# A change to a kernel

A Trainium2 kernel in raw Bass. Each change is traced through the code before it is run; then its result is given, and at the end why.

## The inputs

From the reference program:

~~~python
D_MODEL = 1024
BATCH = 1
SEQ = 256
DEPTH = 2
CHUNK = 64
HEAD_DIM = 64
ATTN_WIDTH = D_MODEL // 2
RWKV_WIDTH = D_MODEL - ATTN_WIDTH
N_Q_HEADS = ATTN_WIDTH // HEAD_DIM
N_KV_HEADS = 2
GQA_GROUP = N_Q_HEADS // N_KV_HEADS
KV_WIDTH = N_KV_HEADS * HEAD_DIM
WINDOW = 128
WINDOW_CHUNKS = WINDOW // CHUNK
N_RWKV_HEADS = RWKV_WIDTH // HEAD_DIM
DECAY_LORA = max(32, int(round(1.8 * D_MODEL ** 0.5 / 32)) * 32)
AAA_LORA = max(32, int(round(1.8 * D_MODEL ** 0.5 / 32)) * 32)
GATE_LORA = max(32, int(round(0.6 * D_MODEL ** 0.8 / 32)) * 32)
RWKV_LNX_EPS = 64e-5
PEER_HEADS = 8
PEER_TOPK = 16
N_SUBKEYS = 128
N_EXPERTS = N_SUBKEYS * N_SUBKEYS
PEER_HALF = 128
PEER_TOKEN_BLOCK = 128
PLE_DIM = 256
NORM_EPS = 1e-6
NEG_INF = -1e30
OFF_Q = 0
OFF_K = OFF_Q + ATTN_WIDTH
OFF_V = OFF_K + KV_WIDTH
OFF_RWKV = OFF_V + KV_WIDTH
RWKV_IN = 3 * RWKV_WIDTH + DECAY_LORA + AAA_LORA + GATE_LORA
IN_WIDTH = OFF_RWKV + RWKV_IN
kernel_name = "hybrid_swa_rwkv7_peer_block"
~~~

The reference program's inputs, by name, type and shape:

~~~text
x: float32 [1, 256, 1024]
p: float32 [2, 1, 256, 256]
norm_mix: float32 [2, 1024]
w_in: float32 [2, 1024, 2592]
b_in: float32 [2, 2592]
attn_sinks: float32 [2, 8]
attn_out_norm: float32 [2, 512]
rwkv_mu: float32 [2, 1824]
rwkv_w0: float32 [2, 512]
rwkv_w_up: float32 [2, 64, 512]
rwkv_a0: float32 [2, 512]
rwkv_a_up: float32 [2, 64, 512]
rwkv_g_up: float32 [2, 160, 512]
rwkv_k_k: float32 [2, 512]
rwkv_k_a: float32 [2, 512]
rwkv_r_k: float32 [2, 8, 64]
rwkv_lnx_w: float32 [2, 512]
rwkv_lnx_b: float32 [2, 512]
w_out: float32 [2, 1024, 1024]
norm_ffn: float32 [2, 1024]
peer_wq: float32 [2, 1024, 2048]
peer_keys: float32 [2, 2, 128, 128]
peer_u: float32 [2, 16384, 1024]
peer_v: float32 [2, 16384, 1024]
norm_ple: float32 [2, 1024]
ple_proj: float32 [2, 256, 1024]
ple_gate: float32 [2, 1024, 1024]
norm_final: float32 [1024]
~~~

## The kernel

This version passes the check below. Parts that the changes do not touch are left out, as marked.

~~~python
from contextlib import ExitStack
import numpy as np
import concourse.bass as bass
from concourse import mybir
F32 = mybir.dt.float32
F32R = mybir.dt.float32r
BF16 = mybir.dt.bfloat16
U32 = mybir.dt.uint32
ALU = mybir.AluOpType
ACT = mybir.ActivationFunctionType
AX = mybir.AxisListType
P = 128
DEPTH, SEQ, D = 2, 256, 1024
TB = SEQ // P
KT = D // P
CHUNK, HD, NH, NKV = 64, 64, 8, 2
NCHUNK = SEQ // CHUNK
EPS, LNX_EPS = 1e-6, 64e-5
EXP_MINUS_HALF = float(np.exp(-0.5))
SLOPES = [float(2.0 ** (-8.0 * (h + 1) / NH)) for h in range(NH)]
RW_TILES, IN_TILES = 15, 21
QKV_TILES, T_K, T_V = 6, 4, 5
T_LORA, T_GATE = 12, 13
# ... lines 24 to 43 left out
DVE_U, DVE_V, DVE_ALL = HELD - POOL_U, 2 * NSUB - HELD, N_ALL - POOL_ALL
C_UV, C_VV = HELD, 3 * HELD
C_GMIX, C_GFFN, C_GPLE, C_BIN, C_MU = 0, 8, 16, 24, 45
C_W0, C_A0, C_KK, C_KA, C_RK, C_LNW, C_LNB, C_AN, C_SINK, C_KEYS = 60, 64, 68, 72, 76, 80, 84, 88, 92, 100
NVEC = C_KEYS + 2 * NSUB
# ... lines 49 to 55 stand in the diff
def spreads_after(e):
    if e < A_LOOP + 4:
        return [e // 2 - A_LOOP // 2] if e in (A_LOOP, A_LOOP + 2) else []
    i, j = divmod(e - A_LOOP - 4, 4)
    g = 6 * i + 2 + 3 * j // 2
    return [g, g + 1] if j % 2 else [g]
def half(c):
    return slice(64 * c, 64 * c + 64)
def side(h, c):
# ... lines 65 to 70 stand in the diff
    order = []
    for i in range(4):
        order += [(4 * g + i, 0), (4 * g + 4 + i, 1)]
    for i in range(4):
        order += [(4 * g + i, 1), (4 * g + 4 + i, 0)]
    return order
class Tile:
    def __init__(self, layer, slab, half, count, low, by_pool):
        self.layer, self.slab, self.half, self.count, self.low, self.by_pool = layer, slab, half, count, low, by_pool
# ... lines 80 to 85 left out
def hybrid_encoder(nc, x, w_slabs, peer_slabs, vecs, consts, p_t, g_final, out):
    with ExitStack() as ctx:
        def sem(name):
            return ctx.enter_context(nc.semaphore(name))
        first = (nc.sbuf_base + 31) // 32 * 8
        def place(name, at, shape, dt=F32):
            return nc.alloc_sbuf_tensor_at(name, [P] + shape, dt, offset=4 * (first + at))
# ... lines 93 to 100 left out
        stat = place("stat", 19168, [256])
        M = 19424
        high = place("high", M, [DEEP, D], F32R)
        low = place("low", M + DEEP * D, [DEEP, D], F32R)
        R = M + 8192
# ... lines 106 to 108 left out
        xn = place("xn", R, [TB, D])
        gfin = place("gfin", R + 6144, [D])
        obuf = place("obuf", R + 8192, [TB, D])
        fpad = place("fpad", R + 2048, [RW_TILES, SEQ + 1])
        fm = place("fm", R + 5904, [RW_TILES, SEQ])
# ... lines 114 to 130 stand in the diff
        rhs = place("rhs", R + 1024, [4, HD])
        sa = place("sa", R + 1536, [4, HD])
        yc = place("yc", R + 6144, [TB, 512])
        ysq = place("ysq", R + 7168, [TB, 512])
        ytmp = place("ytmp", R + 8192, [4, SEQ])
        lg0 = place("lg0", R + 10240, [NH, P])
# ... lines 137 to 143 stand in the diff
        vtok = place("vtok", R + 15360, [TB, 512])
        btok = place("btok", R + 16384, [TB, 512])
        ktok = place("ktok", R + 17408, [TB, 512])
        avec = place("avec", R + 17408, [4, SEQ])
        bonus_v = place("bonus_v", R + 18432, [4, SEQ])
        gT = place("gT", R + 19456, [4, SEQ])
        aT = place("aT", R + 20480, [6, SEQ])
        ST = place("ST", R + 20480, [2, 4, HD])
        vtA = place("vtA", R + 22016, [TB, P])
        ao = place("ao", R + 22272, [TB, 512])
        xw_t = place("xw_t", R + 23296, [SEQ])
        xg_s = place("xg_s", R + 23552, [2, SEQ])
# ... lines 156 to 180 left out
        PS = ctx.enter_context(nc.psum_tensor("PS", [P, 8, 512], F32))
        ident = cst[:, K_ID:K_ID + P]
        ones2 = cst[:, K_ONES:K_ONES + P]
        iota = cst[:, K_IOTA:K_IOTA + NSUB]
        iota16 = cst[:, K_IOTA16:K_IOTA16 + TOPK]
        ssq, rstd = stat[:, 0:2], stat[:, 2:4]
        amax, anm, arow, asink, aden = (stat[:, 8 + 16 * i:24 + 16 * i] for i in range(5))
        gmean, gvar = stat[:, 96:112], stat[:, 112:128]
# ... lines 189 to 194 stand in the diff
        in_x0, in_x1, in_c, in_c2, in_v, in_p, in_g, p_hi, p_lo = (sem(n) for n in ("in_x0", "in_x1", "in_c", "in_c2", "in_v", "in_p", "in_g", "p_hi", "p_lo"))
        filled = [sem(f"filled{i}") for i in range(RING)]
        part_hi, low_dve, low_pool, part_used = (sem(n) for n in ("part_hi", "low_dve", "low_pool", "part_used"))
        zeros_made = sem("zeros_made")
        sumsq, rms, xn_ready, xT_ps, hT_hi, hT_lo = (sem(n) for n in ("sumsq", "rms", "xn_ready", "xT_ps", "hT_hi", "hT_lo"))
        x_ready = sem("x_ready")
        bq_ready, in_evac, mixed = (sem(n) for n in ("bq_ready", "in_evac", "mixed"))
        vtA_ps, vtA_ready, sc_ps, lg_made, nm_ready, p_ready = (sem(n) for n in ("vtA_ps", "vtA_ready", "sc_ps", "lg_made", "nm_ready", "p_ready"))
        pT_ps, pT_ready, pv_ps, ao_ready, ao_ssq, ao_ms, ao_rms, ao_normed, aoT_ps, yTa_hi, yTa_ready = (
# ... lines 204 to 211 stand in the diff
            sem(n) for n in ("prod_ps", "prod_ready", "mt_ready", "m_ps", "xm_ready", "px_ready", "xpt_ps", "x_ps", "x_made"))
        rhs_ps, rhs_ready, sa_ps, sa_ready, y_ps, y_ready, st_ps, st_ready, wend_ready = (
            sem(n) for n in ("rhs_ps", "rhs_ready", "sa_ps", "sa_ready", "y_ps", "y_ready", "st_ps", "st_ready", "wend_ready"))
        yc_ready, ysq_ready, yv_ready, ystd, yn_ready, yT_ps, yg_ready, yTr_hi, yTr_ready = (
            sem(n) for n in ("yc_ready", "ysq_ready", "yv_ready", "ystd", "yn_ready", "yT_ps", "yg_ready", "yTr_hi", "yTr_ready"))
        q_ready, psc_ps, psc_ready = (sem(n) for n in ("q_ready", "psc_ps", "psc_ready"))
        bd_ready, bexp_ready, slot_ready, slot_ps, slot_T = (sem(n) for n in ("bd_ready", "bexp_ready", "slot_ready", "slot_ps", "slot_T"))
        parts_made, repeated = sem("parts_made"), sem("repeated")
        is_i2_made, hots_made, spread_ps, gated = (sem(n) for n in ("is_i2_made", "hots_made", "spread_ps", "gated"))
        ga_ready, w_hi, w_lo, peer_ps = (sem(n) for n in ("ga_ready", "w_hi", "w_lo", "peer_ps"))
        sgm_ready, ple_sum = (sem(n) for n in ("sgm_ready", "ple_sum"))
        out_ready, out_done = sem("out_ready"), sem("out_done")
        dve_step, act_step, pool_step = sem("dve_step"), sem("act_step"), sem("pool_step")
# ... lines 225 to 232 left out
        def _(sp):
# ... lines 234 to 236 left out
            def load(layer, n, src):
                sp.dma_start(ring[:, n % RING, :], src).then_inc(filled[n % RING], 16)
            def wait_free(L, n):
# ... lines 240 to 242 left out
                if before == S_LORA:
                    sp.wait_ge(lora_ps, 3 * (Lb + 1))
# ... lines 245 to 291 left out
        def _(pool):
            pool.memset(zeros[:], 0.0).then_inc(zeros_made, 1)
            pool.memset(minus_half, -0.5).then_inc(pool_step, 1)
            pool.wait_ge(pool_step, 1)
            steps = [1]
            def link(ins):
                steps[0] += 1
                ins.then_inc(pool_step, 1)
                pool.wait_ge(pool_step, steps[0])
            def norm(r):
                for tb in range(TB):
                    pool.wait_ge(sumsq, TB * r + tb + 1)
                    link(pool.tensor_scalar(rstd[:, tb:tb + 1], ssq[:, tb:tb + 1], EPS, None, ALU.add))
                    pool.tensor_tensor(rstd[:, tb:tb + 1], rstd[:, tb:tb + 1], minus_half, ALU.pow).then_inc(rms, 1)
            for L in range(DEPTH):
# ... lines 307 to 324 stand in the diff
                    pool.wait_ge(part_hi, tile.count + 1)
                    b = tile.count % DEEP
                    pool.tensor_tensor(low[:, b], raw(tile.slab, tile.half), high[:, b].bitcast(F32), ALU.subtract).then_inc(low_pool, 1)
                def split_tile(half, place, count, j):
                    pool.wait_ge(part_hi, count + 1)
                    b = (c0[L] + j) % DEEP
                    pool.tensor_tensor(low[:, b], ring[:, place, half * D:(half + 1) * D], high[:, b].bitcast(F32), ALU.subtract).then_inc(low_pool, 1)
# ... lines 332 to 337 left out
        def _(act):
            steps = [0]
            def link(ins):
                steps[0] += 1
                ins.then_inc(act_step, 1)
                act.wait_ge(act_step, steps[0])
            def split(tile):
# ... lines 345 to 347 left out
                act.copy(high[:, tile.count % DEEP], raw(tile.slab, tile.half)).then_inc(part_hi, 1)
            def norm(r, gain, meanwhile=None):
                for tb in range(TB):
# ... lines 351 to 354 left out
                    act.activation(xn[:, tb], xres[:, tb], ACT.Square, scale=D ** -0.5, accum_out=ssq[:, tb:tb + 1]).then_inc(sumsq, 1)
# ... lines 356 to 359 left out
                for k in range(KT):
                    act.wait_ge(xT_ps, 4 * r + k // 2 + 1)
                    act.activation(hTh[:, k], PS[:, k // 2, (k % 2) * SEQ:(k % 2 + 1) * SEQ], ACT.Identity, scale=gain[:, k:k + 1]).then_inc(hT_hi, 1)
            for L in range(DEPTH):
                V = vec[:, L]
# ... lines 365 to 375 left out
                if L == 0:
                    act.wait_ge(in_p, 16)
                    act.copy(pTh[:], praw[:]).then_inc(p_hi, 1)
                def exps(tb):
# ... lines 380 to 384 left out
                    act.activation(asink[:, tb * NH:(tb + 1) * NH], asink[:, tb * NH:(tb + 1) * NH], ACT.Exp).then_inc(p_ready, 1)
                def evacuate_pT(n):
                    act.wait_ge(pT_ps, 6 * L + n + 1)
                    src = PS[:, PT_BANKS[n]]
                    if n < 2:
                        act.copy(PT0[:, 4 * n:4 * n + 4], src.rearrange("p (a b) -> p a b", a=4)).then_inc(pT_ready, 1)
                    else:
                        act.copy(PT1[:, 2 * (n - 2):2 * (n - 1)], src.rearrange("p (a c b) -> p a c b", a=2, c=2)).then_inc(pT_ready, 1)
                for m in range(IN_TILES):
                    tile = projection_tile(L, "in", m)
                    act.wait_ge(part_used, tile.count + 1)
                    src = PS[:, 4 + m % 4, 0:SEQ]
                    if m == 0:
                        act.wait_ge(bq_ready, L + 1)
                    if m < T_K:
                        act.activation(aT[:, m], src, ACT.Identity, bias=bq8[:, m:m + 1], scale=HD ** -0.5).then_inc(in_evac, 1)
                    else:
                        dst = aT[:, m] if m < QKV_TILES else fpad[:, m - QKV_TILES, 1:SEQ + 1]
                        act.activation(dst, src, ACT.Identity, bias=V[:, C_BIN + m:C_BIN + m + 1]).then_inc(in_evac, 1)
                    if m + 4 < IN_TILES:
                        split(projection_tile(L, "in", m + 4))
                    if m == 8:
                        act.wait_ge(vtA_ps, L + 1)
                        act.copy(vtA[:], PS[:, 0, 0:TB * P]).then_inc(vtA_ready, 1)
# ... lines 409 to 414 left out
                    elif m == 14:
                        for n in range(2, 6):
                            evacuate_pT(n)
                    elif m == 17:
# ... lines 419 to 459 stand in the diff
                        act.wait_ge(m_ps, 4 * ((LEVELS - 1) * L + lv - 1) + g + 1)
                        act.copy(PX[:, 4 * g:4 * g + 4], four(PS[:, g, 0:4 * CHUNK])).then_inc(px_ready, 1)
                    if lv == LEVELS - 1:
                        continue
                    for g in range(4):
                        act.wait_ge(x_ps, 4 * ((LEVELS - 1) * L + lv) + g + 1)
                        act.copy(X[:, 4 * g:4 * g + 4], four(PS[:, 4 + g, 0:4 * CHUNK])).then_inc(x_made, 1)
                    if lv:
                        split(projection_tile(L, "out", lv - 1))
                act.activation(ahead, zeros[:, 0:1], ACT.Sqrt)
                quarter = lambda v, c: v[:, c // 2, (c % 2) * 256:(c % 2 + 1) * 256]
                def square(c):
                    act.wait_ge(yc_ready, NCHUNK * L + c + 1)
                    act.activation(quarter(ysq, c), quarter(yc, c), ACT.Square, scale=HD ** -0.5).then_inc(ysq_ready, 1)
                def root(c):
                    act.wait_ge(yv_ready, NCHUNK * L + c + 1)
                    act.activation(gvar[:, 4 * c:4 * c + 4], gvar[:, 4 * c:4 * c + 4], ACT.Sqrt).then_inc(ystd, 1)
                for c in range(NCHUNK):
                    act.wait_ge(sa_ps, 2 * (NCHUNK * L + c + 1))
                    act.copy(sa[:].rearrange("p (a b) d -> p a (b d)", a=2), PS[:, B_SA:B_SA + 2, 0:128]).then_inc(sa_ready, 1)
# ... lines 480 to 483 left out
                    act.wait_ge(y_ps, 2 * (NCHUNK * L + c + 1))
                    act.copy(quarter(ytok, c).rearrange("p (a b) -> p a b", a=2), PS[:, B_Y:B_Y + 2, 0:128]).then_inc(y_ready, 1)
                root(NCHUNK - 2)
# ... lines 487 to 491 left out
                for n in range(2):
                    act.wait_ge(yg_ready, 2 * L + n + 1)
                    act.copy(hTh[:, 4 + 2 * n:6 + 2 * n], ytmp[:, 2 * n:2 * n + 2]).then_inc(yTr_hi, 1)
# ... lines 495 to 498 left out
                def scores_out(m):
                    act.wait_ge(psc_ps, HC * L + m + 1)
                    act.copy(sc[:, :, m], PS[:, m % 4, 0:SEQ].rearrange("p (a b) -> p a b", a=TB)).then_inc(psc_ready, 1)
                for m in range(HC):
                    tile = projection_tile(L, "wq", m)
                    act.wait_ge(part_used, tile.count + 1)
                    act.copy(qT[:, m], PS[:, 4 + m % 4, 0:SEQ]).then_inc(q_ready, 1)
# ... lines 506 to 510 left out
                def split_tile(count, j, place, half, fill):
                    act.wait_ge(part_used, c0[L] + count - DEEP + 1)
                    act.wait_ge(filled[place], fill)
                    act.copy(high[:, (c0[L] + j) % DEEP], ring[:, place, half * D:(half + 1) * D]).then_inc(part_hi, 1)
# ... lines 515 to 522 left out
                def split_w(s, place, j, v_before):
                    act.wait_ge(part_used, c0[L] + 1 + v_before)
                    act.copy(WH[:, j % 2:j % 2 + 1], GA[:, bass.ds(place, 1)]).then_inc(w_hi, 1)
                g0 = NGROUPS * NQ * L
                def repeat(g, group, b):
# ... lines 528 to 530 left out
                    act.copy(repeats[:, b], decoded[:, :, tokens].unsqueeze(3).broadcast_to([P, 5, GROUP, REP])).then_inc(repeated, 1)
                def exponentials(tb):
                    act.wait_ge(bd_ready, TB * L + tb + 1)
                    act.activation(slot[:, 2, tb], slot[:, 2, tb], ACT.Exp).then_inc(bexp_ready, 1)
# ... lines 535 to 545 left out
                for e in range(A_SECOND // 8 * 8, A_LOOP):
                    if e == A_SECOND:
                        exponentials(1)
                    if e == A_TOP:
                        act.wait_ge(slot_ps, L + 1)
                        act.copy(decoded[:, 0:2], PS[:, 4].rearrange("p (a b) -> p a b", a=2))
                        act.copy(gate_T[:], PS[:, 5, 0:SEQ]).then_inc(slot_T, 1)
# ... lines 553 to 636 left out
                for n in range(4):
                    act.activation(sgm[:, n // 2, (n % 2) * 512:(n % 2 + 1) * 512], PS[:, n], ACT.Sigmoid).then_inc(sgm_ready, 1)
# ... lines 639 to 643 left out
        def _(dve):
            steps = [0]
            def link(ins):
                steps[0] += 1
                ins.then_inc(dve_step, 1)
                dve.wait_ge(dve_step, steps[0])
            def split(tile):
                dve.wait_ge(part_hi, tile.count + 1)
                b = tile.count % DEEP
                dve.tensor_tensor(low[:, b], raw(tile.slab, tile.half), high[:, b].bitcast(F32), ALU.subtract).then_inc(low_dve, 1)
            def norm(r, gain, meanwhile=None):
                for tb in range(TB):
                    dve.wait_ge(rms, TB * r + tb + 1)
                    dve.tensor_scalar(xn[:, tb], xres[:, tb], rstd[:, tb:tb + 1], None, ALU.mult).then_inc(xn_ready, 1)
                if meanwhile:
                    meanwhile()
                for k in range(KT):
                    dve.wait_ge(hT_hi, KT * r + k // 2 * 2 + 2)
                    dve.scalar_tensor_tensor(hTl[:, k], PS[:, k // 2, (k % 2) * SEQ:(k % 2 + 1) * SEQ], gain[:, k:k + 1],
                                             hTh[:, k].bitcast(F32), ALU.mult, ALU.subtract).then_inc(hT_lo, 1)
            def bc(col, n):
                return col.unsqueeze(2).broadcast_to([P, col.shape[1], n])
            for L in range(DEPTH):
                V = vec[:, L]
# ... lines 668 to 677 left out
                if L == 0:
                    dve.wait_ge(p_hi, 1)
                    dve.tensor_tensor(pTl[:], praw[:], pTh[:].bitcast(F32), ALU.subtract).then_inc(p_lo, 1)
                    dve.wait_ge(in_c2, 16)
                    dve.tensor_copy(iota_half[:], iota)
                dve.tensor_scalar(bq8, V[:, C_BIN:C_BIN + T_K], HD ** -0.5, None, ALU.mult).then_inc(bq_ready, 1)
# ... lines 684 to 687 left out
                def logits(tb, h0, h1, banks):
                    nk = P * (tb + 1)
                    dist = cst[:, K_DIST1:K_DIST1 + nk] if tb else cst[:, K_DIST0:K_DIST0 + nk]
                    for h in range(h0, h1):
                        at, per = (h - h0) * nk, 512 // nk
                        src = PS[:, banks[(h - h0) // per], at % 512:at % 512 + nk]
                        ins = dve.scalar_tensor_tensor((lg1 if tb else lg0)[:, h], dist, -SLOPES[h], src, ALU.mult, ALU.add)
                    ins.then_inc(lg_made, 1)
                def maxima(tb):
# ... lines 697 to 700 left out
                    dve.tensor_tensor(asink[:, c], sinks, amax[:, c], ALU.subtract).then_inc(nm_ready, 1)
                for m in range(IN_TILES):
# ... lines 703 to 710 left out
                    if m == IN_TILES - 1:
                        ins.then_inc(mixed, 1)
# ... lines 713 to 720 left out
                    elif m == 10:
                        dve.wait_ge(sc_ps, 3 * L + 3)
                        logits(1, 4, NH, (1, 2))
                        dve.wait_ge(lg_made, 3 * (L + 1))
                        maxima(1)
                    elif m == 16:
                        for tb in range(TB):
                            c = slice(tb * NH, (tb + 1) * NH)
                            dve.wait_ge(p_ready, TB * L + tb + 1)
                            link(dve.tensor_tensor(aden[:, c], arow[:, c], asink[:, c], ALU.add))
                            link(dve.reciprocal(aden[:, c], aden[:, c]))
                            dve.wait_ge(pv_ps, TB * L + tb + 1)
                            dve.tensor_tensor(ao[:, tb].rearrange("p (h d) -> p h d", h=NH),
                                              PS[:, 1 + tb].rearrange("p (h d) -> p h d", h=NH),
                                              bc(aden[:, c], HD), ALU.mult).then_inc(ao_ready, 1)
                    elif m == 18:
                        dve.wait_ge(ao_ssq, TB * (L + 1))
                        dve.tensor_scalar(assq, assq, 1.0 / 512, EPS, ALU.mult, ALU.add).then_inc(ao_ms, 1)
                        dve.wait_ge(ao_rms, L + 1)
# ... lines 740 to 797 stand in the diff
                        dve.wait_ge(xpt_ps, 4 * ((LEVELS - 1) * L + lv - 1) + g + 1)
                        dve.tensor_tensor(XT[:, gs], XT[:, gs], four(PS[:, g, 0:4 * CHUNK]), ALU.add).then_inc(xm_ready, 1)
                    if 2 <= lv < LEVELS - 1:
                        split(projection_tile(L, "out", lv - 2))
                def group_norm(c, part):
                    cs = slice(4 * c, 4 * c + 4)
                    y4, yc4, ysq4 = (v[:, c // 2, (c % 2) * 256:(c % 2 + 1) * 256].rearrange("p (h d) -> p h d", h=4) for v in (ytok, yc, ysq))
                    if part == 0:
                        dve.wait_ge(y_ready, NCHUNK * L + c + 1)
                        link(dve.tensor_reduce(gmean[:, cs], y4, AX.X, ALU.add))
                        link(dve.tensor_scalar(gmean[:, cs], gmean[:, cs], -1.0 / HD, None, ALU.mult))
                        dve.tensor_tensor(yc4, y4, bc(gmean[:, cs], HD), ALU.add).then_inc(yc_ready, 1)
                    elif part == 1:
                        dve.wait_ge(ysq_ready, NCHUNK * L + c + 1)
                        link(dve.tensor_reduce(gvar[:, cs], ysq4, AX.X, ALU.add))
                        dve.tensor_scalar(gvar[:, cs], gvar[:, cs], LNX_EPS, None, ALU.add).then_inc(yv_ready, 1)
                    else:
                        dve.wait_ge(ystd, NCHUNK * L + c + 1)
                        link(dve.reciprocal(gvar[:, cs], gvar[:, cs]))
                        dve.tensor_tensor(yc4, yc4, bc(gvar[:, cs], HD), ALU.mult).then_inc(yn_ready, 1)
                dve.wait_ge(wend_ready, L + 1)
                for c in range(NCHUNK):
                    dve.wait_ge(rhs_ps, 2 * (NCHUNK * L + c + 1))
# ... lines 821 to 829 left out
                    dve.wait_ge(st_ps, 2 * ((NCHUNK - 1) * L + c + 1))
# ... lines 831 to 834 left out
                    if c:
                        link(dve.tensor_tensor(state, pairs(ST[:, (c - 1) % 2]), gain, ALU.add))
                        dve.tensor_tensor(state, state, decay, ALU.mult).then_inc(st_ready, 1)
                    else:
                        dve.tensor_tensor(state, gain, decay, ALU.mult).then_inc(st_ready, 1)
# ... lines 840 to 850 left out
                dve.wait_ge(g_ready, L + 1)
                for n in range(2):
# ... lines 853 to 859 left out
                    dve.tensor_tensor(ytmp[:, ts], ytmp[:, ts], gT[:, ts], ALU.mult).then_inc(yg_ready, 1)
                for n in range(2):
                    dve.wait_ge(yTr_hi, 2 * L + n + 1)
                    ks = slice(4 + 2 * n, 6 + 2 * n)
                    dve.tensor_tensor(hTl[:, ks], ytmp[:, 2 * n:2 * n + 2], hTh[:, ks].bitcast(F32), ALU.subtract).then_inc(yTr_ready, 1)
# ... lines 865 to 875 left out
                def split_tile(count, j, place, half):
                    dve.wait_ge(part_hi, c0[L] + 1 + count)
                    b = (c0[L] + j) % DEEP
                    dve.tensor_tensor(low[:, b], ring[:, place, half * D:(half + 1) * D], high[:, b].bitcast(F32), ALU.subtract).then_inc(low_dve, 1)
# ... lines 880 to 1042 left out
        def _(pe):
            mm = pe.matmul
# ... lines 1045 to 1051 left out
            def keep_warm(bank, n):
                for _ in range(n):
                    mm(PS[:, bank], zeros[:], cst[:, 0:512], start=True, stop=True)
# ... lines 1055 to 1080 left out
            for L in range(DEPTH):
                V = vec[:, L]
                norm(3 * L)
                def scores(tb, h0, h1, banks):
                    nk = P * (tb + 1)
                    for h in range(h0, h1):
                        r = slice(64 * (h // 4), 64 * (h // 4) + 64)
                        at, per = (h - h0) * nk, 512 // nk
# ... lines 1089 to 1107 left out
                for m in range(IN_TILES):
# ... lines 1109 to 1129 left out
                    elif m == 16:
                        for tb in range(TB):
                            pe.wait_ge(pT_ready, 6 * L + (6 if tb else 3))
                            for h in range(NH):
                                for s in range(tb + 1):
                                    ins = mm(PS[:, 1 + tb, h * HD:(h + 1) * HD], PT1[:, h, s] if tb else PT0[:, h],
                                             vtA[:, s, HD * (h // 4):HD * (h // 4 + 1)], start=s == 0, stop=s == tb)
                            ins.then_inc(pv_ps, 1)
                pe.wait_ge(pT_ready, 6 * (L + 1))
                pe.wait_ge(in_evac, IN_TILES * (L + 1))
                pe.wait_ge(ao_normed, L + 1)
                for k in range(4):
                    for tb in range(TB):
# ... lines 1143 to 1199 stand in the diff
                def columns(s):
                    return slice(CHUNK * (s % 4), CHUNK * (s % 4 + 1))
                def scan(bank, c, left, right, start, stop, done=None):
                    for n, h in enumerate(SCAN_ORDER):
                        o = (skewed(h) % 2) * HD
                        out = half(h % 2) if bank == B_ST else half(side(h, c))
                        ins = mm(PS[out, bank + skewed(h) // 2, o:o + HD], left(h), right(h), start=start and h // 2 % 2 == 0, stop=stop,
# ... lines 1207 to 1209 left out
                at = lambda h, c: half(side(h, c))
                token = lambda v, c: lambda h: v[at(h, c), h % 2, c // 2 * 256 + h // 2 * HD:c // 2 * 256 + (h // 2 + 1) * HD]
                product = lambda q, c: lambda h: prods[at(h, c), c // 2 * NH + h, q]
                column = lambda v, c: lambda h: v[at(h, c), skewed(h)]
                state = lambda c: lambda h: ST[half(h % 2), (c - 1) % 2, skewed(h)]
                decayed = lambda q, c: lambda h: ar[half(h % 2), h // 2, c // 2, q, half(c % 2)]
                def values(c):
                    scan(B_RHS, c, product(2, c), token(vtok, c), True, c == 0, None if c else rhs_ps)
# ... lines 1218 to 1230 stand in the diff
                            values(0)
                            new_state(0)
                        for g in (0, 2):
                            pe.wait_ge(px_ready, 4 * ((LEVELS - 1) * L + lv - 1) + g + 2)
                            for s, c in two_groups(g):
                                ins = mm(PS[half(c), s // 4, columns(s)], PX[half(c), s], XT[half(c), s], start=True, stop=True)
                                if (s, c) in ((4 * g + 3, 1), (4 * g + 7, 0)):
                                    ins.then_inc(xpt_ps, 1)
                    if lv == LEVELS - 1:
# ... lines 1240 to 1245 stand in the diff
                                ins.then_inc(x_ps, 1)
                pe.wait_ge(xm_ready, 4 * LEVELS * (L + 1))
                for c in range(NCHUNK):
                    if c:
                        pe.wait_ge(st_ready, (NCHUNK - 1) * L + c)
                        scan(B_RHS, c, decayed(0, c), state(c), False, True, rhs_ps)
                        if c < NCHUNK - 1:
                            new_state(c)
                        pe.wait_ge(y_ready, NCHUNK * L + c)
                        scan(B_Y, c, decayed(1, c), state(c), True, False)
                    pe.wait_ge(rhs_ready, NCHUNK * L + c + 1)
                    scan(B_SA, c, lambda h: XT[at(h, c), c // 2 * NH + h], column(rhs, c), True, True, sa_ps)
                    if c < NCHUNK - 1:
                        values(c + 1)
                    pe.wait_ge(sa_ready, NCHUNK * L + c + 1)
                    if c < NCHUNK - 1:
# ... lines 1262 to 1264 left out
                def transpose_y(tb, done=None):
                    pe.wait_ge(yn_ready, NCHUNK * L + 2 * tb + 2)
# ... lines 1267 to 1274 left out
                pe.wait_ge(y_ready, NCHUNK * (L + 1))
# ... lines 1276 to 1343 left out
                for c in range(3):
                    for tb in range(TB):
                        at = (c % 2) * SEQ + tb * P
# ... lines 1347 to 1378 left out
def shape_constants():
# ... lines 1380 to 1387 left out
    for lv in range(LEVELS):
        bs, bt = row >> lv, col >> lv
# ... lines 1390 to 1418 left out
    for L in range(DEPTH):
# ... lines 1420 to 1458 left out
~~~

## The check

Each version is built for the chip and then run in the instruction-level simulator with its race detector on. The run must end, and the outputs must be finite and agree with the reference within bounds. A version can fail by a data race, a semaphore race, a deadlock, NaN or inf, wrong values, a read of memory that it has not written, or a refusal by the build. The simulator fills memory that was never written with NaN and refuses most reads of bytes that still belong to an earlier tile.

## Change 1, to the kernel above

~~~diff
--- before.py
+++ after.py
@@ -49,7 +49,7 @@
 K_ID, K_ONES, K_PMASK, K_LMASK, K_EYE, K_RESET, K_DIST0, K_DIST1, K_IOTA, K_IOTA16 = 0, 128, 256, 384, 768, 832, 1088, 1216, 1472, 1600
 NCONST = 1616
 LEVELS = 6
-PT_BANKS, AOT_BANKS = (3, 0, 1, 2, 3, 0), (3, 0)
+PT_BANKS, AOT_BANKS = (3, 0, 1, 2, 3, 0), (2, 3)
 def fills(layer, n):
     per_layer = S_ALL // RING - (1 if n % RING else 0)
     return layer * per_layer + n // RING + 1
@@ -65,6 +65,8 @@
     return (c + h) % 2
 def skewed(h):
     return h // 2 if h % 2 == 0 else (h // 2 + 2) % 4
+TOK_BANKS = (2, 6, 4)
+PROD_BANKS = (0, 1, 2, 3, 6, 7, 4, 5)
 SCAN_ORDER = (0, 1, 2, 3, 5, 4, 7, 6)
 B_SA, B_Y, B_RHS, B_ST = 0, 2, 4, 6
 def two_groups(g):
@@ -114,17 +116,15 @@
         prods = place("prods", R + 2048, [TB * NH, 4, CHUNK])
         sw = place("sw", M, [4, SEQ])
         csum = place("csum", M + 1024, [4, SEQ])
-        cprev = place("cprev", M + 2048, [4, SEQ])
-        winv = place("winv", M + 3072, [4, SEQ])
-        wprev = place("wprev", M + 4096, [4, SEQ])
+        wedge = place("wedge", M + 2048, [4, NCHUNK, CHUNK + 1])
+        winv = place("winv", M + 4096, [4, SEQ])
         kk = place("kk", M + 5120, [4, SEQ])
         sqk = place("sqk", M + 6144, [4, SEQ])
         kmod = place("kmod", M + 6144, [4, SEQ])
-        rnorm = place("rnorm", M + 7168, [4, SEQ])
         bvec = place("bvec", M + 8192, [4, SEQ])
         rkprod = place("rkprod", M + 9216, [4, SEQ])
-        Mt = place("Mt", R + 6144, [2, TB * NH, CHUNK])
-        X = place("X", R + 8192, [TB * NH, CHUNK])
+        Mt = (place("Mt0", R + 6144, [TB * NH, CHUNK]), place("Mt1", R + 10240, [TB * NH, CHUNK]))
+        X = place("X", M + 7168, [TB * NH, CHUNK])
         PX = place("PX", R + 9216, [TB * NH, CHUNK])
         XT = place("XT", R + 21504, [TB * NH, CHUNK])
         ytok = place("ytok", R, [TB, 512])
@@ -137,7 +137,6 @@
         lg1 = place("lg1", R + 11264, [NH, 2 * P])
         PT0 = place("PT0", R + 13312, [NH, P])
         PT1 = place("PT1", R + 14336, [NH, 2, P])
-        wcum = place("wcum", R + 10240, [4, SEQ])
         ar = place("ar", R + 11264, [4, TB, 2, P])
         bt = place("bt", R + 13312, [4, SEQ])
         kt = place("kt", R + 14336, [4, SEQ])
@@ -189,6 +188,7 @@
         assq, arstd = stat[:, 128:130], stat[:, 130:132]
         gsum = stat[:, 136:144]
         bq8 = stat[:, 144:148]
+        knrm = stat[:, 176:192]
         wend = stat[:, 160:176].rearrange("p (c k) -> p c k", c=NCHUNK)
         minus_half, ahead = stat[:, 148:149], stat[:, 149:150]
         junk = PS
@@ -204,8 +204,8 @@
             sem(n) for n in ("pT_ps", "pT_ready", "pv_ps", "ao_ready", "ao_ssq", "ao_ms", "ao_rms", "ao_normed", "aoT_ps", "yTa_hi", "yTa_ready"))
         lora_in, lora_ps, gates_ready, g_ready = (sem(n) for n in ("lora_in", "lora_ps", "gates_ready", "g_ready"))
         kk_ready = sem("kk_ready")
-        sqk_ready, kss_ps, kss_max, knorm, csum_ready, decay_ready = (
-            sem(n) for n in ("sqk_ready", "kss_ps", "kss_max", "knorm", "csum_ready", "decay_ready"))
+        sqk_ready, kss_ps, kss_max, knorm, rn_ps, csum_ready, decay_ready = (
+            sem(n) for n in ("sqk_ready", "kss_ps", "kss_max", "knorm", "rn_ps", "csum_ready", "decay_ready"))
         rk_ready, bonus_ps, bonus_ready, bkt_ready, tok_ps, tok_ready = (
             sem(n) for n in ("rk_ready", "bonus_ps", "bonus_ready", "bkt_ready", "tok_ps", "tok_ready"))
         prod_ps, prod_ready, mt_ready, m_ps, xm_ready, px_ready, xpt_ps, x_ps, x_made = (
@@ -307,18 +307,21 @@
                 norm(3 * L)
                 pool.wait_ge(ao_ms, L + 1)
                 pool.tensor_tensor(arstd, assq, minus_half.broadcast_to([P, TB]), ALU.pow).then_inc(ao_rms, 1)
+                pool.wait_ge(kss_max, L + 1)
+                pool.tensor_tensor(knrm, knrm, minus_half.broadcast_to([P, TB * NH]), ALU.pow).then_inc(knorm, 1)
                 pool.wait_ge(in_c2, 16)
                 level = lambda lv, n: cst[:, K_LMASK + lv * CHUNK:K_LMASK + (lv + 1) * CHUNK].unsqueeze(1).broadcast_to([P, n, CHUNK])
                 for g in range(4):
                     pool.wait_ge(prod_ready, 8 * L + 2 * g + 2)
-                    for lv in range(2):
-                        pool.tensor_tensor(Mt[:, lv, 4 * g:4 * g + 4], prods[:, 4 * g:4 * g + 4, 0], level(lv, 4), ALU.mult).then_inc(mt_ready, 1)
+                    pool.tensor_tensor(Mt[0][:, 4 * g:4 * g + 4], prods[:, 4 * g:4 * g + 4, 0], level(0, 4), ALU.mult).then_inc(mt_ready, 1)
+                for g in range(4):
+                    pool.tensor_tensor(Mt[1][:, 4 * g:4 * g + 4], prods[:, 4 * g:4 * g + 4, 0], level(1, 4), ALU.mult).then_inc(mt_ready, 1)
                 for lv in range(2, LEVELS):
                     if lv == 2:
                         pool.wait_ge(xm_ready, 4 * LEVELS * L + 4)
                     else:
                         pool.wait_ge(m_ps, 4 * (LEVELS - 1) * L + 4 * (lv - 2))
-                    pool.tensor_tensor(Mt[:, lv % 2], prods[:, :, 0], level(lv, 16), ALU.mult).then_inc(mt_ready, 1)
+                    pool.tensor_tensor(Mt[lv % 2][:], prods[:, :, 0], level(lv, 16), ALU.mult).then_inc(mt_ready, 1)
                 norm(3 * L + 1)
                 for k in range(WQ_DVE, HC):
                     tile = projection_tile(L, "wq", k)
@@ -419,41 +422,34 @@
                         act.wait_ge(ao_ready, TB * (L + 1))
                         for tb in range(TB):
                             act.activation(PS[:, 1 + tb], ao[:, tb], ACT.Square, accum_out=assq[:, tb:tb + 1]).then_inc(ao_ssq, 1)
+                act.wait_ge(mixed, L + 1)
+                act.activation(xw_t[0:64], fm[0:64, T_LORA], ACT.Tanh).then_inc(lora_in, 1)
                 for k in range(4):
                     act.wait_ge(aoT_ps, 2 * L + k // 2 + 1)
                     act.activation(hTh[:, k], PS[:, AOT_BANKS[k // 2], (k % 2) * SEQ:(k % 2 + 1) * SEQ], ACT.Identity, scale=V[:, C_AN + k:C_AN + k + 1]).then_inc(yTa_hi, 1)
-                act.wait_ge(mixed, L + 1)
-                for t in range(4):
-                    ins = act.activation(sqk[:, t], fm[:, 4 + t], ACT.Square, scale=V[:, C_KK + t:C_KK + t + 1])
-                ins.then_inc(sqk_ready, 1)
-                act.activation(xw_t[0:64], fm[0:64, T_LORA], ACT.Tanh).then_inc(lora_in, 1)
-                act.wait_ge(kss_max, L + 1)
-                act.activation(rnorm[:], rnorm[:], ACT.Sqrt).then_inc(knorm, 1)
-                act.activation(xg_s[:, :, :], fm[:, T_GATE:T_GATE + 2], ACT.Sigmoid).then_inc(lora_in, 1)
-                act.wait_ge(lora_ps, 3 * L + 1)
-                act.wait_ge(yTa_ready, L + 1)
+                act.activation(stat[:, 151:152], minus_half, ACT.Sigmoid)
+                act.wait_ge(lora_ps, 3 * L + 2)
                 for t in range(4):
                     ins = act.activation(sw[:, t], PS[:, t // 2, (t % 2) * SEQ:(t % 2 + 1) * SEQ], ACT.Sigmoid, bias=V[:, C_W0 + t:C_W0 + t + 1])
                 ins.then_inc(gates_ready, 1)
-                act.wait_ge(lora_ps, 3 * L + 2)
                 for t in range(4):
-                    ins = act.activation(avec[:, t], PS[:, 2 + t // 2, (t % 2) * SEQ:(t % 2 + 1) * SEQ], ACT.Sigmoid, bias=V[:, C_A0 + t:C_A0 + t + 1])
+                    ins = act.activation(avec[:, t], PS[:, 4 + t // 2, (t % 2) * SEQ:(t % 2 + 1) * SEQ], ACT.Sigmoid, bias=V[:, C_A0 + t:C_A0 + t + 1])
                 ins.then_inc(gates_ready, 1)
-                act.wait_ge(lora_ps, 3 * L + 3)
-                act.copy(gT[:], PS[:, 4:6].rearrange("p a (b c) -> p (a b) c", b=2)).then_inc(g_ready, 1)
-                act.wait_ge(csum_ready, 2 * L + 1)
-                act.activation(wcum[:], csum[:], ACT.Exp, scale=-EXP_MINUS_HALF).then_inc(decay_ready, 1)
+                act.activation(xg_s[:, :, :], fm[:, T_GATE:T_GATE + 2], ACT.Sigmoid).then_inc(lora_in, 1)
+                act.activation(stat[:, 150:151], minus_half, ACT.Exp)
+                act.wait_ge(csum_ready, L + 1)
+                act.activation(wedge[:, :, :, 1:], csum[:].rearrange("p t (c s) -> p t c s", c=NCHUNK), ACT.Exp, scale=-EXP_MINUS_HALF).then_inc(decay_ready, 1)
                 act.activation(winv[:], csum[:], ACT.Exp, scale=EXP_MINUS_HALF).then_inc(decay_ready, 1)
-                act.wait_ge(csum_ready, 2 * L + 2)
-                act.activation(wprev[:], cprev[:], ACT.Exp, scale=-EXP_MINUS_HALF).then_inc(decay_ready, 1)
-                ends = wcum[:].rearrange("p t (c s) -> p c t s", c=NCHUNK)[:, :, :, CHUNK - 1]
-                act.wait_ge(decay_ready, 3 * L + 1)
+                ends = wedge[:, :, :, CHUNK].rearrange("p t c -> p c t")
+                act.wait_ge(decay_ready, 2 * L + 1)
                 act.copy(wend[0:64], ends[0:64])
                 act.copy(wend[64:128, :, 0:2], ends[64:128, :, 2:4])
                 act.copy(wend[64:128, :, 2:4], ends[64:128, :, 0:2]).then_inc(wend_ready, 1)
+                act.wait_ge(lora_ps, 3 * L + 3)
+                act.copy(gT[:], PS[:, 2:4].rearrange("p a (b c) -> p (a b) c", b=2)).then_inc(g_ready, 1)
                 for n, dst in enumerate((vtok, btok, ktok)):
                     act.wait_ge(tok_ps, 2 * (3 * L + n + 1))
-                    act.copy(dst[:], PS[:, 2 * n:2 * n + 2]).then_inc(tok_ready, 1)
+                    act.copy(dst[:], PS[:, TOK_BANKS[n]:TOK_BANKS[n] + 2]).then_inc(tok_ready, 1)
                 four = lambda a: a.rearrange("p (a b) -> p a b", a=4)
                 for lv in range(LEVELS):
                     for g in range(4 if lv else 0):
@@ -740,58 +736,58 @@
                         for tb in range(TB):
                             ins = dve.tensor_scalar(ao[:, tb], ao[:, tb], arstd[:, tb:tb + 1], None, ALU.mult)
                         ins.then_inc(ao_normed, 1)
+                for t in range(4):
+                    ins = dve.tensor_scalar(kk[:, t], fm[:, 4 + t], V[:, C_KK + t:C_KK + t + 1], None, ALU.mult)
+                link(ins)
+                dve.tensor_tensor(sqk[:], kk[:], kk[:], ALU.mult).then_inc(sqk_ready, 1)
+                dve.memset(wedge[:, :, :, 0:1], 1.0)
                 for k in range(4):
                     dve.wait_ge(yTa_hi, 4 * L + k // 2 * 2 + 2)
                     ins = dve.scalar_tensor_tensor(hTl[:, k], PS[:, AOT_BANKS[k // 2], (k % 2) * SEQ:(k % 2 + 1) * SEQ], V[:, C_AN + k:C_AN + k + 1],
                                                    hTh[:, k].bitcast(F32), ALU.mult, ALU.subtract)
                 ins.then_inc(yTa_ready, 1)
-                for t in range(4):
-                    ins = dve.tensor_scalar(kk[:, t], fm[:, 4 + t], V[:, C_KK + t:C_KK + t + 1], None, ALU.mult)
                 dve.wait_ge(kss_ps, L + 1)
-                dve.tensor_scalar(rnorm[:], PS[:, 6:8].rearrange("p a (b c) -> p (a b) c", b=2), 1e-24, None, ALU.max).then_inc(kss_max, 1)
-                dve.wait_ge(knorm, L + 1)
-                dve.reciprocal(rnorm[:], rnorm[:]).then_inc(kk_ready, 1)
+                dve.tensor_scalar(knrm, PS[:, 6, 0:TB * NH], 1e-24, None, ALU.max).then_inc(kss_max, 1)
                 dve.wait_ge(gates_ready, 2 * L + 1)
                 for t in range(4):
                     ins = dve.tensor_tensor_scan(csum[:, t], cst[:, K_RESET:K_RESET + SEQ], sw[:, t], 0.0, ALU.mult, ALU.add)
                 ins.then_inc(csum_ready, 1)
-                dve.wait_ge(csum_ready, 2 * L + 1)
-                dve.tensor_tensor(cprev[:], csum[:], sw[:], ALU.subtract).then_inc(csum_ready, 1)
                 dve.wait_ge(gates_ready, 2 * L + 2)
                 for t in range(4):
                     ins = dve.tensor_scalar(kmod[:, t], avec[:, t], 1.0, V[:, C_KA + t:C_KA + t + 1], ALU.subtract, ALU.mult)
                 link(ins)
-                link(dve.scalar_tensor_tensor(kmod[:], kmod[:], 1.0, fm[:, 4:8], ALU.add, ALU.mult))
+                dve.scalar_tensor_tensor(kmod[:], kmod[:], 1.0, fm[:, 4:8], ALU.add, ALU.mult)
+                dve.wait_ge(rn_ps, L + 1)
+                link(dve.tensor_tensor(kk[:], kk[:], PS[:, 6:8].rearrange("p a (b c) -> p (a b) c", b=2), ALU.mult))
+                link(dve.tensor_tensor(bvec[:], kk[:], avec[:], ALU.mult))
+                dve.wait_ge(decay_ready, 2 * (L + 1))
+                halves = lambda t: t[:].rearrange("p a (b c s) -> p (a b) c s", b=TB, c=2)
+                edges = wedge[:].rearrange("p t (b c) s -> p (t b) c s", b=TB)
+                dve.tensor_tensor(bt[:], bvec[:], winv[:], ALU.mult)
+                dve.tensor_tensor(kt[:], kmod[:], winv[:], ALU.mult).then_inc(bkt_ready, 1)
+                arv = ar[:].rearrange("p a b q (c s) -> p (a b) q c s", c=2)
+                dve.scalar_tensor_tensor(arv[:, :, 0], halves(kk), -1.0, edges[:, :, :, 0:CHUNK], ALU.mult, ALU.mult)
+                dve.tensor_tensor(arv[:, :, 1], fm[:, 0:4].rearrange("p a (b c s) -> p (a b) c s", b=TB, c=2), edges[:, :, :, 1:], ALU.mult).then_inc(bkt_ready, 1)
                 for t in range(4):
                     ins = dve.scalar_tensor_tensor(rkprod[:, t], fm[:, t], V[:, C_RK + t:C_RK + t + 1], kmod[:, t], ALU.mult, ALU.mult)
                 ins.then_inc(rk_ready, 1)
-                dve.wait_ge(kk_ready, L + 1)
-                link(dve.tensor_tensor(kk[:], kk[:], rnorm[:], ALU.mult))
-                link(dve.tensor_tensor(bvec[:], kk[:], avec[:], ALU.mult))
-                dve.wait_ge(decay_ready, 3 * (L + 1))
-                v8 = lambda t: t[:].rearrange("p a (b c) -> p (a b) c", b=TB)
-                dve.tensor_tensor(bt[:], bvec[:], winv[:], ALU.mult)
-                dve.tensor_tensor(kt[:], kmod[:], winv[:], ALU.mult).then_inc(bkt_ready, 1)
-                arv = ar[:].rearrange("p a b c d -> p (a b) c d")
-                dve.scalar_tensor_tensor(arv[:, :, 0], v8(kk), -1.0, v8(wprev), ALU.mult, ALU.mult)
-                dve.tensor_tensor(arv[:, :, 1], fm[:, 0:4].rearrange("p a (b c) -> p (a b) c", b=TB), v8(wcum), ALU.mult).then_inc(bkt_ready, 1)
-                dve.wait_ge(bonus_ps, L + 1)
-                dve.tensor_tensor(bonus_v[:], PS[:, 6:8].rearrange("p a (b c) -> p (a b) c", b=2), fm[:, 8:12], ALU.mult).then_inc(bonus_ready, 1)
                 pm = cst[:, K_PMASK:K_PMASK + 2 * CHUNK].unsqueeze(1).unsqueeze(1).broadcast_to([P, 2, 2, 2 * CHUNK])
                 eye = cst[:, K_EYE:K_EYE + CHUNK].unsqueeze(1).broadcast_to([P, 4, CHUNK])
                 four = lambda a: a.rearrange("p (a b) -> p a b", a=4)
                 def first_inverse(g):
-                    dve.wait_ge(mt_ready, 12 * L + 2 * g + 1)
-                    dve.tensor_tensor(XT[:, 4 * g:4 * g + 4], Mt[:, 0, 4 * g:4 * g + 4], eye, ALU.add).then_inc(xm_ready, 1)
+                    dve.wait_ge(mt_ready, 12 * L + g + 1)
+                    dve.tensor_tensor(XT[:, 4 * g:4 * g + 4], Mt[0][:, 4 * g:4 * g + 4], eye, ALU.add).then_inc(xm_ready, 1)
                 for n in range(8):
                     dve.wait_ge(prod_ps, 8 * L + n + 1)
                     s = 4 * (n // 2) + n % 2
                     ins = dve.tensor_tensor(prods[:, s:s + 3:2].rearrange("p s (k j) b -> p s k (j b)", k=2),
-                                            PS[:, n].rearrange("p (s k j) -> p s k j", s=2, k=2), pm, ALU.mult)
+                                            PS[:, PROD_BANKS[n]].rearrange("p (s k j) -> p s k j", s=2, k=2), pm, ALU.mult)
                     ins.then_inc(prod_ready, 1)
                     if n >= 3 and n % 2:
                         first_inverse(n // 2 - 1)
                 first_inverse(3)
+                dve.wait_ge(bonus_ps, L + 1)
+                dve.tensor_tensor(bonus_v[:], PS[:, 6:8].rearrange("p a (b c) -> p (a b) c", b=2), fm[:, 8:12], ALU.mult).then_inc(bonus_ready, 1)
                 for lv in range(1, LEVELS):
                     for g in range(4):
                         gs = slice(4 * g, 4 * g + 4)
@@ -1143,57 +1139,58 @@
                         ins = pe.transpose(PS[:, AOT_BANKS[k // 2], (k % 2) * SEQ + tb * P:(k % 2) * SEQ + (tb + 1) * P], ao[:, tb, k * P:(k + 1) * P], ident)
                     if k % 2:
                         ins.then_inc(aoT_ps, 1)
-                keep_warm(6, 4)
-                pe.wait_ge(sqk_ready, L + 1)
-                for n in range(2):
-                    ins = mm(PS[:, 6 + n], ones2, sqk[:, 2 * n:2 * n + 2].rearrange("p a b -> p (a b)"), start=True, stop=True)
-                ins.then_inc(kss_ps, 1)
                 pe.wait_ge(filled[S_LORA % RING], 16 * fills(L, S_LORA))
                 w = ring[:, S_LORA % RING, :]
-                pe.wait_ge(yTa_ready, L + 1)
+                pe.wait_ge(mixed, L + 1)
+                for t in range(4):
+                    ins = mm(PS[:, 4 + t // 2, (t % 2) * SEQ:(t % 2 + 1) * SEQ], w[64:128, t * P:(t + 1) * P], fm[64:128, T_LORA], start=True, stop=True)
+                ins.then_inc(lora_ps, 1)
                 pe.wait_ge(lora_in, 2 * L + 1)
                 for t in range(4):
                     ins = mm(PS[:, t // 2, (t % 2) * SEQ:(t % 2 + 1) * SEQ], w[0:64, t * P:(t + 1) * P], xw_t[0:64], start=True, stop=True)
                 ins.then_inc(lora_ps, 1)
+                pe.wait_ge(sqk_ready, L + 1)
+                for tb in range(TB):
+                    for t in range(4):
+                        o = tb * NH + 2 * t
+                        ins = mm(PS[:, 6, o:o + 2], sqk[:, t, tb * P:(tb + 1) * P], ones2[:, 0:P:HD], start=True, stop=True)
+                ins.then_inc(kss_ps, 1)
+                pe.wait_ge(knorm, L + 1)
                 for t in range(4):
-                    ins = mm(PS[:, 2 + t // 2, (t % 2) * SEQ:(t % 2 + 1) * SEQ], w[64:128, t * P:(t + 1) * P], fm[64:128, T_LORA], start=True, stop=True)
-                ins.then_inc(lora_ps, 1)
+                    for tb in range(TB):
+                        o, at = tb * NH + 2 * t, (t % 2) * SEQ + tb * P
+                        for e in range(2):
+                            ins = mm(PS[half(e), 6 + t // 2, at:at + P], knrm[:, o + e:o + e + 1].broadcast_to([P, HD]), ident, start=True, stop=True)
+                ins.then_inc(rn_ps, 1)
+                pe.wait_ge(yTa_ready, L + 1)
                 pe.wait_ge(lora_in, 2 * (L + 1))
                 for t in range(4):
-                    dst = PS[:, 4 + t // 2, (t % 2) * SEQ:(t % 2 + 1) * SEQ]
+                    dst = PS[:, 2 + t // 2, (t % 2) * SEQ:(t % 2 + 1) * SEQ]
                     mm(dst, w[:, 512 + t * P:512 + (t + 1) * P], xg_s[:, 0], start=True, stop=False)
                     ins = mm(dst, w[0:32, 1024 + t * P:1024 + (t + 1) * P], xg_s[0:32, 1], start=False, stop=True)
                 ins.then_inc(lora_ps, 1)
-                pe.wait_ge(kss_max, L + 1)
-                pe.wait_ge(rk_ready, L + 1)
-                for n in range(2):
-                    ins = mm(PS[:, 6 + n], ones2, rkprod[:, 2 * n:2 * n + 2].rearrange("p a b -> p (a b)"), start=True, stop=True)
-                ins.then_inc(bonus_ps, 1)
                 pe.wait_ge(gates_ready, 2 * (L + 1))
                 pe.wait_ge(g_ready, L + 1)
                 for n, src in enumerate((fm[:, 8:12], bt, kt)):
                     if n == 1:
-                        keep_warm(2, 4)
                         pe.wait_ge(bkt_ready, 2 * L + 1)
                     for c in range(NCHUNK):
                         for h in range(NH):
                             o, r = c // 2 * 256 + h // 2 * HD, half(h % 2)
-                            ins = mm(PS[half(side(h, c)), 2 * n + h % 2, o:o + HD], src[r, h // 2, 64 * c:64 * c + 64], ident[r, r], start=True, stop=True)
+                            ins = mm(PS[half(side(h, c)), TOK_BANKS[n] + h % 2, o:o + HD], src[r, h // 2, 64 * c:64 * c + 64], ident[r, r], start=True, stop=True)
                             if c == NCHUNK - 1 and h >= NH - 2:
                                 ins.then_inc(tok_ps, 1)
                 pe.wait_ge(bkt_ready, 2 * (L + 1))
                 for g in range(4):
-                    if g < 3:
-                        pe.wait_ge(tok_ready, 3 * L + g + 1)
-                    else:
-                        pe.wait_ge(bonus_ready, L + 1)
+                    if g:
+                        pe.wait_ge(tok_ready, 3 * L + g)
                     for k in range(2):
                         for q, src in enumerate((bt, kt)):
                             for odd, c in ((0, 0), (1, 0), (0, 1), (1, 1)):
                                 s = 4 * g + odd + 2 * k
                                 h, tb = s % NH, s // NH
                                 r = half(odd)
-                                ins = mm(PS[half(side(h, c)), 2 * g + odd, 256 * k + 128 * q:256 * k + 128 * (q + 1)], src[r, h // 2, tb * P + 64 * c:tb * P + 64 * c + 64],
+                                ins = mm(PS[half(side(h, c)), PROD_BANKS[2 * g + odd], 256 * k + 128 * q:256 * k + 128 * (q + 1)], src[r, h // 2, tb * P + 64 * c:tb * P + 64 * c + 64],
                                          ar[r, h // 2, tb, :, half(c)], start=True, stop=True)
                                 if k == 1 and q == 1 and c == 1:
                                     ins.then_inc(prod_ps, 1)
@@ -1218,13 +1215,17 @@
                 def new_state(c):
                     scan(B_ST, c, token(ktok, c), token(vtok, c), True, False)
                 pe.wait_ge(prod_ready, 8 * (L + 1))
+                pe.wait_ge(rk_ready, L + 1)
+                for n in range(2):
+                    ins = mm(PS[:, 6 + n], ones2, rkprod[:, 2 * n:2 * n + 2].rearrange("p a b -> p (a b)"), start=True, stop=True)
+                ins.then_inc(bonus_ps, 1)
                 for lv in range(LEVELS):
                     if lv:
                         for g in (0, 2):
-                            pe.wait_ge(mt_ready, 12 * L + (2 * g + 4 if lv == 1 else 7 + lv))
+                            pe.wait_ge(mt_ready, 12 * L + (g + 6 if lv == 1 else 7 + lv))
                             pe.wait_ge(x_made, 4 * ((LEVELS - 1) * L + lv - 1) + g + 2)
                             for s, c in two_groups(g):
-                                ins = mm(PS[half(c), s // 4, columns(s)], Mt[half(c), lv % 2, s], X[half(c), s], start=True, stop=True)
+                                ins = mm(PS[half(c), s // 4, columns(s)], Mt[lv % 2][half(c), s], X[half(c), s], start=True, stop=True)
                                 if (s, c) in ((4 * g + 3, 1), (4 * g + 7, 0)):
                                     ins.then_inc(m_ps, 1)
                         if lv == LEVELS - 1:
@@ -1240,6 +1241,8 @@
                         continue
                     for g in (0, 2):
                         pe.wait_ge(xm_ready, 4 * (LEVELS * L + lv) + g + 2)
+                        if lv == 0 and g:
+                            pe.wait_ge(bonus_ready, L + 1)
                         for s, c in two_groups(g):
                             ins = mm(PS[half(c), 4 + s // 4, columns(s)], XT[half(c), s], ident[half(c), half(c)], start=True, stop=True)
                             if (s, c) in ((4 * g + 3, 1), (4 * g + 7, 0)):
~~~

### Trace

1. The diff, hunk by hunk.
 - `AOT_BANKS` moves from (3, 0) to (2, 3).
 - `TOK_BANKS` (2, 6, 4) and `PROD_BANKS` (0, 1, 2, 3, 6, 7, 4, 5) are new.
 - Placement: `wedge` at M+2048 replaces `cprev`, `wprev` and `wcum`. `winv` moves to M+4096. `rnorm` goes. `Mt` splits into R+6144 and R+10240. `X` moves from R+8192 to M+7168.
 - `knrm = stat[:, 176:192]` and semaphore `rn_ps` are new.
 - Pool: a power on `knrm`, and Mt0 for all groups before Mt1.
 - ACT: tanh first, two dummy activations, `gT` later, two `decay_ready` per layer.
 - DVE: `kk`/`sqk` early, bonus after the products.
 - PE: lora order a, w, g; norms through banks 6 and 7; bonus after `prod_ready`; a `bonus_ready` wait at level 0.

2. AOT banks. Banks 1 and 2 hold the pv results and the ACT `Square` junk. That junk leads `ao_ssq` → `ao_ms` → `ao_rms` → `ao_normed`, and PE has `pe.wait_ge(ao_normed, L + 1)` before the transposes. Bank 3 is freed by `pe.wait_ge(pT_ready, 6 * (L + 1))`. ACT and DVE share banks 2 and 3 in turn: DVE waits `yTa_hi` for 2, then 4, so it reads bank 2 while ACT may read bank 3. This closes.

3. Lora banks. The a part goes to banks 4 and 5 after `in_evac` 21(L+1), and the w part to banks 0 and 1. ACT waits `lora_ps` 3L+2, which covers both. The g part goes to banks 2 and 3 after `yTa_ready`, which ends the AOT reads. `lora_in` counts tanh as 2L+1 and the gate as 2L+2, matching both PE waits.

4. Norms. `mm(PS[:, 6, o:o + 2], sqk..., ones2[:, 0:P:HD])` puts token rows against two heads, for o = 0, 2, 4, 6, 8, ..., 14. Is clearing the bank's bits with each `start=True` harmful? Each output is one matmul, and by the Trainium skill's PSUM page only bits are cleared, not data; so no. DVE reads 16 columns into `knrm`, and Pool raises them to -0.5 in SBUF, so Pool does not touch PSUM. PE then multiplies the broadcast column by `ident`, giving knrm[n] on 64 partitions. Bank 6 is rewritten only after `knorm`, which follows the DVE read. The names are written before they are read: `kss_max` → `knorm` → `rn_ps`.

5. `kk`, `sqk` and `wedge` in the M region. This region also holds `high` and `low`. DVE writes `kk` (M+5120) and `sqk` (M+6144) after the `mixed` instruction of m = 20. That mix uses the last tile's projection, evacuated after `part_used` for it, so PE has finished with the parts; the exact wait is in left-out lines. `kmod` over `sqk` follows the `kss_ps` wait. `wedge` is 4·4·65 = 1040 words, M+2048 to M+3088, clear of `winv`. Column 0 is the DVE memset and columns 1 to 64 are ACT's exponentials, so every edge is written. `wend` waits `decay_ready` 2L+1, which is the `wedge` write.

6. Token and product banks. vtok uses 2 and 3 after `g_ready`. btok uses 6 and 7 after `bkt_ready` 2L+1, which follows the linked `kk` read of banks 6:8. ktok uses 4 and 5 after `gates_ready`. Product groups use 0/1, 2/3, 6/7, 4/5 with `tok_ready` 3L+1, +2, +3 for g = 1, 2, 3. Each wait matches the bank's last reader.

7. Deadlock? PE's vtok step needs `g_ready`; ACT's `gT` copy needs `csum_ready`; DVE's scan needs `gates_ready` 2L+1; that needs only `lora_ps` 3L+2, issued before the norms. `yTa_ready` precedes DVE's `kss_ps` wait. The chain has no cycle.

8. Mt counts. Mt0 g = 0..3 makes 1..4, and `first_inverse(g)` waits g+1. Mt1 makes 5..8; PE at level 1 waits 6 and 8. Level 2 waits 9 and level 5 waits 12, out of 12 per layer. Level 2 overwrites Mt0 after `xm_ready` 4; level 3 overwrites Mt1 after `m_ps` 4. This closes.

9. Late bonus. `bonus_v` reads `fm[:, 8:12]`, words R+7952 to R+8976. Mt0 ends at R+7168, and PX starts at R+9216. X no longer lies there. PE waits `bonus_ready` before the level-0 transposes into banks 6 and 7. This closes.

10. X at M+7168: 16·64 = 1024 words, M+7168 to M+8192. `low = place("low", M + DEEP * D, [DEEP, D], F32R)`. DEEP stands in left-out lines, but `split(projection_tile(L, "in", m + 4))` runs straight after `part_used` for tile m, which requires at least 4 slots, and `R = M + 8192` fits exactly 4. Then low[3] is M+4096+3072 = M+7168, the same words as X. Does any split write low[3] while X lives?

11. The splits during the levels. ACT: `if lv: split(projection_tile(L, "out", lv - 1))`. DVE: `if 2 <= lv < LEVELS - 1: split(projection_tile(L, "out", lv - 2))`, so tiles 0, 1, 2 at lv = 2, 3, 4. `dve.wait_ge(part_hi, tile.count + 1)` makes the count follow ACT's issue order. With the 21 "in" tiles of layer 0 as 0..20, "out" tiles 0, 1, 2 are 21, 22, 23, in slots 1, 2, 3. The definition of `projection_tile` is left out, so this numbering is inferred from the wait. At lv = 2 DVE writes M+5120 and at lv = 3 M+6144, holding dead `kk` and `kmod`. At lv = 4 it writes low[3], which is X.

12. Is X dead at lv = 4? ACT at lv = 4 does `act.copy(X[:, 4 * g:4 * g + 4], ...)` after `x_ps`, because only lv = 5 takes `continue`. PE at lv = 5 reads `X[half(c), s]` against Mt[1]. So X is live into lv = 5.

13. Does anything order the two? DVE issues its last `xm_ready` of lv = 4, then the split. The split waits only `part_hi` 24, which ACT gave at the end of lv = 3. PE's transposes wait `xm_ready`, and ACT's X copies wait `x_ps`; neither waits for the split, whose increment is `low_dve`. DVE waits nothing from ACT's lv = 4 copies before the split. Hence DVE's 1024-word write and ACT's X copy, and PE's lv = 5 read, are unordered on the same bytes. Earlier X reads at lv = 4 are covered by `xpt_ps`, so the fault is this last round. If DEEP were 5, low[2] would be M+7168 and tile 1 (count 22) would meet X at lv = 3 in the same way.

14. Remaining places. The dummies at `stat` 150 and 151 lie between `ahead` (149) and `wend` (160), and `knrm` ends at 192 of 256. Mt1 at R+10240 to R+11264 covers the dead `lg0` and the removed `wcum`, and ends where `ar` begins. These close.

15. Forecast. The bank, count and deadlock checks hold; the one fault found is X sharing low[3] with the split of "out" tile 2 in layer 0, with no semaphore between. The race detector should meet it at level 4 before any output is compared; spoiled values would only follow later. The remaining doubt is the left-out tile numbering.

Verdict before the run: it fails with a data race (chance of passing: 14 in 100).

### Result

The version failed with a data race.

~~~text
RaceCondition: Single-core race (core 0)
WRITE(X_80) without proper synchronization with prior op WRITE(low_59) which is DVE instruction #160, but this WRITE is only synchronized with DVE instructions through #157.
Prior Instruction I-5121 : DVE TensorTensor wait:S[part_hi]>=24 out=[dt.float32r@low_59_set+3072:[[4096, 128], [1, 1024]]] in=[dt.float32@ring_52_set+2048:[[8192, 128], [1, 1024]], dt.float32@high_58_set+3072:[[4096, 128], [1, 1024]]] op=AluOpType.subtract  update:S[low_dve]++1
Current Instruction I-1329 : ACT TensorCopy wait:S[x_ps]>=17 out=[dt.float32@X_80_set:[[1024, 128], [1, 256]]] in=[dt.float32@PS_set+2048:[[4096, 128], [1, 256]]]  update:S[x_made]++1
~~~

## Trying a fix

Steps 10 to 13 found it: the prior op is DVE's split into low offset 3072 (`part_hi` >= 24), the current one ACT's X copy at `x_ps` >= 17, the first of level 4. X needs words outside `high` and `low`: R+7168, vacated by the second half of Mt.

~~~diff
--- before.py
+++ after.py
@@ -125,5 +125,5 @@
         rkprod = place("rkprod", M + 9216, [4, SEQ])
         Mt = (place("Mt0", R + 6144, [TB * NH, CHUNK]), place("Mt1", R + 10240, [TB * NH, CHUNK]))
-        X = place("X", M + 7168, [TB * NH, CHUNK])
+        X = place("X", R + 7168, [TB * NH, CHUNK])
         PX = place("PX", R + 9216, [TB * NH, CHUNK])
         XT = place("XT", R + 21504, [TB * NH, CHUNK])
~~~

X now fills R+7168 to R+8192, between Mt0 and PX and outside the split slots. The late bonus reads `fm[:, 8:12]` from R+7952: X groups 0 to 2 end at R+7936, and group 3 follows PE's `bonus_ready` wait through `x_ps`. `ysq` takes these words only after ACT's level-5 `m_ps` waits. Old Mt was live here at nearly the same time. A later fault in layer 1, hidden so far, is the main risk. Chance of passing: 87 in 100.

The patched version passed the check.

The run confirms that moving `X` to R+7168 cures the fault: `X` no longer shares words with `low`, and no wait was added. It also shows no further fault in either layer under this check; the patched version was not run on a chip. Nothing of the change is given up; only the address of `X` differs. Group 3 now depends on the `bonus_ready` wait that the change already had. Some placements and code stand in left-out lines, so for any other user of these words the passing run is the only evidence.

## Why change 1 failed

Two writes to the same bytes need an order; the rule comes from the message, and the Trainium skill's architecture page calls unsynced access to the same memory a real hazard. Before the change `X` stood at R+8192, outside `high` and `low`. A chip can be harmed: a split that lands between ACT's copy and PE's level-5 read spoils `X`, and one that lands before the copy likely loses its low part (chip not run).

The trace in hindsight. Step 13 decided it, on the addresses of step 10 and the tile counts of step 11. Steps 10 and 11 rested on left-out lines for DEEP and for the numbering in `projection_tile`; the message settles both, with four slots and count 23 for that split. The alternative in step 13, DEEP of 5, falls away. The exact guard on the early `kk` and `sqk` writes in step 5 stays in left-out lines; the patched version keeps those writes and passes. The run of the patched version showed no second fault.

To carry over. When a buffer is moved into a region shared with a ring of slots, work out which slot it covers, and list the writes and reads of that slot by tile count. Each tile's use of the slot must end before the buffer's first write or begin after its last use, and something in the code must hold that order, such as a chain of semaphore waits. An order between the two writes alone is not enough if the later one destroys data that is still to be read.
